# A change to a kernel

A Trainium2 kernel in raw Bass. Each change is traced through the code before it is run; then its result is given, and at the end why.

## The inputs

From the reference program:

~~~python
D_MODEL = 1024
BATCH = 1
SEQ = 1024
DEPTH = 1
DEC_BATCH = 8
DEC_SEQ = 1
PAST_LEN = 8192
PAGE_SIZE = 128
D_ATTN = D_MODEL // 2
D_CONV = D_MODEL // 2
N_HEADS = 8
HEAD_DIM = D_ATTN // N_HEADS
N_KV_HEADS = N_HEADS
N_IDX_HEADS = 8
IDX_DIM = 64
TOPK_MAX = 256
CONV_W = 31
N_BUCKETS = 32
MAX_DISTANCE = 128
Q_BLOCK = 128
EPS = 1e-6
D_IN_PROJ = 2 * D_ATTN + 2 * N_KV_HEADS * HEAD_DIM + N_IDX_HEADS * IDX_DIM + IDX_DIM + N_IDX_HEADS + 3 * D_CONV
kernel_name = "hymba_dsa_conformer_decode_step"
_drawn_inputs = setup_inputs
def setup_inputs(seed: int = 0) -> dict:
    key = jax.random.key(seed)
    ks = jax.random.split(key, 20)
    n_pages = PAST_LEN // PAGE_SIZE
    n_phys = (DEC_BATCH * n_pages * 5) // 4
    nrm = jax.random.normal
    f32 = jnp.float32
    x_prompt = nrm(ks[0], (BATCH, SEQ, D_MODEL), f32)
    x_sample = nrm(ks[1], (DEC_BATCH, DEC_SEQ, D_MODEL), f32)
    cache_k = nrm(ks[2], (DEPTH, n_phys, PAGE_SIZE, N_KV_HEADS, HEAD_DIM), f32)
    cache_v = nrm(ks[3], (DEPTH, n_phys, PAGE_SIZE, N_KV_HEADS, HEAD_DIM), f32)
    cache_k_idx = nrm(ks[4], (DEPTH, n_phys, PAGE_SIZE, IDX_DIM), f32)
    state_conv = 0.5 * nrm(ks[5], (DEPTH, DEC_BATCH, CONV_W - 1, D_CONV), f32)
    page_table = jax.random.permutation(ks[6], n_phys)[:DEC_BATCH * n_pages].reshape(DEC_BATCH, n_pages).astype(jnp.int32)
    rel_bias = 0.5 * nrm(ks[7], (N_BUCKETS, N_HEADS), f32)
    norm_g = 1.0 + 0.05 * nrm(ks[8], (DEPTH, D_MODEL), f32)
    w_in = nrm(ks[9], (DEPTH, D_MODEL, D_IN_PROJ), f32) * (D_MODEL ** -0.5)
    q_norm_g = 1.0 + 0.05 * nrm(ks[10], (DEPTH, HEAD_DIM), f32)
    k_norm_g = 1.0 + 0.05 * nrm(ks[11], (DEPTH, HEAD_DIM), f32)
    dw_w = nrm(ks[12], (DEPTH, CONV_W, D_CONV), f32) * (CONV_W ** -0.5)
    dw_b = 0.02 * nrm(ks[13], (DEPTH, D_CONV), f32)
    ln_g = 1.0 + 0.05 * nrm(ks[14], (DEPTH, D_CONV), f32)
    ln_b = 0.02 * nrm(ks[15], (DEPTH, D_CONV), f32)
    w_out = nrm(ks[16], (DEPTH, D_ATTN + D_CONV, D_MODEL), f32) * ((D_ATTN + D_CONV) ** -0.5)
    return {'x_prompt': x_prompt, 'x_sample': x_sample, 'cache_k': cache_k, 'cache_v': cache_v,
            'cache_k_idx': cache_k_idx, 'state_conv': state_conv, 'page_table': page_table,
            'rel_bias': rel_bias, 'norm_g': norm_g, 'w_in': w_in, 'q_norm_g': q_norm_g,
            'k_norm_g': k_norm_g, 'dw_w': dw_w, 'dw_b': dw_b, 'ln_g': ln_g, 'ln_b': ln_b,
            'w_out': w_out}
def setup_inputs(seed=0):
    import zlib
    import numpy as np
    out = dict(_drawn_inputs(seed))
    spreads = {}
    factors = {'rel_bias': 3.054, 'q_norm_g': 8.0, 'dw_b': 5.588, 'ln_g': 3.714, 'ln_b': 8.0}
    for name, (base, spread) in spreads.items():
        noise = np.random.default_rng([zlib.crc32(name.encode()), seed]).standard_normal(out[name].shape)
        drawn = base * np.exp(spread * noise) if base else spread * noise
        out[name] = jnp.asarray(drawn.astype(out[name].dtype))
    for name, factor in factors.items():
        out[name] = (out[name] * factor).astype(out[name].dtype)
    return out
~~~

## The kernel

This version passes the check below. Parts that the changes do not touch are left out, as marked.

~~~python
import concourse.bass as bass
from concourse import mybir
F32 = mybir.dt.float32
BF16 = mybir.dt.bfloat16
U16 = mybir.dt.uint16
U32 = mybir.dt.uint32
I32 = mybir.dt.int32
ALU = mybir.AluOpType
ACT = mybir.ActivationFunctionType
AXX = mybir.AxisListType.X
P = 128
D = 1024
KC = D // P
SEQ = 1024
NT = SEQ // P
NB = 8
ROWS = SEQ + NB
H = 8
# ... lines 19 to 21 left out
PAST = 8192
PAGE = 128
NPAGE = PAST // PAGE
SEGS = 16
SEG = PAST // SEGS
CW = 31
# ... lines 28 to 37 left out
def bucket_edges():
# ... lines 39 to 43 left out
    b = np.where(n < 16, n, np.minimum(large, NBK - 1))
    return b, [int(np.argmax(b >= m)) for m in range(NBK)]
def constants():
# ... lines 47 to 50 left out
    parts["mean"] = np.full((P, P), 1.0 / DA)
# ... lines 52 to 54 left out
    parts["segbase"] = ((p % SEGS) * SEG)[:, None]
# ... lines 56 to 99 left out
        before = [(self.ds[u], self.n[u]) for u in self.units if self.n[u] and self.units[u] & self.units[unit]]
# ... lines 101 to 103 left out
    def full(self, tag):
        u, n = self.at[tag]
        return self.fs[u], n
# ... lines 107 to 113 left out
def build(nc, offs, x_prompt, x_sample, cache_k, cache_v, cache_ki, state_conv, page_table, rel_bias, norm_g,
# ... lines 115 to 120 left out
    def region(nbytes):
        o = at[0]
        at[0] += (nbytes + 31) // 32 * 32
        return o
# ... lines 125 to 129 left out
    def sb(name, shape, dt, off=None):
        return nc.alloc_sbuf_tensor_at(name, shape, dt, offset=region(nbytes(shape, dt)) if off is None else off)
    rXT = region(KC * ROWS * 4)
    rW = region(2 * KC * 512 * 4)
    rQK = region(2 * 4 * SEQ * 4)
    rV = region(NT * 512 * 4)
    rQI = region(4 * SEQ * 4)
    rGC = region(4 * SEQ * 4)
    rU = region(4 * (CW - 1 + SEQ) * 4)
    rSC = region(4480 * 4)
    rKI = region(SEQ * 4)
    rTP = region(H * BAND * 4)
    rKV = region(8256)
# ... lines 143 to 168 left out
    stN = sb("stN", [120, 2, 512], F32, rGC + 8192)
# ... lines 170 to 175 left out
    conv = uT[:, :, CW - 1:CW - 1 + SEQ]
# ... lines 177 to 187 left out
    junk = sb("junk", [P, SEQ], BF16, rKV + 4096)
    srow = sb("srow", [NB, 512], F32, rKV + 6176)
    KVr = sb("KVr", [P, 3, 512], F32, rKV)
    dE = sb("dE", [P, SEG + 1], F32, rQK)
    dC = sb("dC", [P, SEG + 1], F32, rQK + 2080)
    dM = sb("dM", [P, SEG + 1], F32, rQK + 4160)
    OH = sb("OH", [P, 2, TOPK], F32, rQK + 6240)
    OA = sb("OA", [P, TOPK], F32, rQK + 8288)
    iota = sb("iota", [P, TOPK], F32, rQK + 9312)
    rbB = sb("rbB", [P, NBK, H], F32, rQK + 10336)
    ge = sb("ge", [P, 16, NBK + 1], F32, rQK)
    ohb = sb("ohb", [P, 16, NBK], F32, rQK + 2144)
    pv3 = sb("pv3", [P, 16, NBK], F32, rQK + 11360)
    Pm = sb("Pm", [P, 3, 1024], F32, rXT)
    PTs = sb("PTs", [P, 4, 1024], F32, rXT + 12288)
    prod = sb("prod", [P, 512], F32, rXT + 28672)
    stP = sb("stP", [P, 240], F32, rXT + 30720)
    Pn = sb("Pn", [P, 2, NB, 32], F32, rXT + 28672)
    LG = sb("LG", [P, 2, NB, H], F32, rXT + 31680)
    kat = [rKI]
    def sk(name, shape, dt):
        o = kat[0]
        kat[0] += (nbytes(shape, dt) + 31) // 32 * 32
        assert kat[0] <= rKI + SEQ * 4
        return sb(name, shape, dt, o)
# ... lines 213 to 223 stand in the diff
        a, n = offs[k]
        return Cc[0:rows, a:a + n]
    ident = const("ident")
    rb = sb("rb", [NBK, H], F32)
    rb0 = sb("rb0", [NB, H], F32)
    gqB = sb("gqB", [P, 2, HD], F32)
    ss = sb("ss", [P, 16], F32)
    rst = sb("rst", [P, 16], F32)
    rtm = sb("rtm", [P, 16], F32)
    nss = sb("nss", [P, 8], F32)
    nrs = sb("nrs", [P, 8], F32)
    ntm = sb("ntm", [P, 8], F32)
    wI = sb("wI", [P, NT, 8], F32)
    sT = sb("sT", [P, 4, 4, NB], F32)
    sx = sb("sx", [P, 4, NB], F32)
    wS = sb("wS", [NB, 8], F32)
    sn = sb("sn", [NB, 16], F32)
    ptN = sb("ptN", [P, 4], I32)
    pageI = sb("pageI", [P, 4], I32)
    pageF = sb("pageF", [P, 4], F32)
    pidx = sb("pidx", [P, 8, 4], U32)
    PTf = sb("PTf", [P, 5], F32)
    chw = sb("chw", [P, 4, CW + 3], F32)
    thr = sb("thr", [P, 8], U32)
    cand = sb("cand", [P, 8], U32)
# ... lines 249 to 267 left out
    cS = sk("cS", [P, 4, NB], F32)
    cSq = sk("cSq", [P, 4, NB], F32)
    rS = sk("rS", [P, 2, NB], F32)
    sums = sk("sums", [P, NT * H], F32)
    mn = sk("mn", [P, 4], F32)
# ... lines 273 to 283 left out
    plan = PsumPlan(nc, units)
# ... lines 285 to 339 left out
    st_in = sem("st_in")
    made = {n: sem(n) for n in (
        "equals_counted", "chosen_counted", "rank_selectors", "cache_rows", "own_key_flags", "key_bias", "decode_u", "decode_conv", "own_logit",
        "logits", "logit_max", "logits_exp", "probs", "probs_cleared", "own_value", "row_masked", "row_scales", "keys_used")}
# ... lines 344 to 347 left out
    at_ready = sem("at_ready")
    row_sums = sem("row_sums")
    lnc = sem("ln_centered")
    lnq = sem("ln_squared")
    lnn = sem("ln_normed")
    lna = sem("ln_act")
    mixc_done = sem("mixc_done")
    x_again = [sem(f"x_again{i}") for i in range(2)]
    y_out = [sem(f"y_out{i}") for i in range(2)]
    NORMED = [("k", t) for t in range(NT + 1)] + [("q", t) for t in list(range(NT - 1, -1, -1)) + [NT]]
    ROW_GROUPS = ["qi", "v"]
    THIRD = ROWS // 3
    PIECES = 12
    QI_PIECES = [2, 5, 8, 11, 0, 1, 3, 4, 6, 7, 9, 10]
    def piece_rows(m):
        a = m % 3 * THIRD
        return a, min(THIRD, SEQ - a)
    RANKED = [(b, tl) for tl in range(2) for par in range(2) for b in range(par, NB, 2)]
    STEPS = [(i, h) for i in range(NT - 1, -1, -1) for h in range(H)]
    INDEX_STEPS = [(i, h) for i in range(2, NT) for h in range(H)]
    DURING_SEARCH = [("v", m) for m in range(9)] + [("ga", m) for m in range(PIECES)] + [("gc", m) for m in range(PIECES)]
    BITS = 31
    ACT_BLOCKS = (7, 6, 4, 2)
    DVE_BLOCKS = (5, 3)
# ... lines 372 to 378 stand in the diff
    Y_ADD = [Y_FROM + (8 * u + 7) // Y_RATE + 1 for u in range(YEARLY)]
    def cached_before(n):
        return min(8, (n + 1) // 5)
    def evacuated_after(r):
        return min(len(DURING_SEARCH), (r + 1) * 33 // 32)
    def zn_stored(n):
        return 16 * sum(1 for j in range(n % 2, n + 1, 2) if NORMED[j][0] == "k")
    block = nc.Block()
    block.__enter__()
    @block.tensor
    def _(pe):
        seen = {}
        def wait(s, v):
            if seen.get(s.name, 0) < v:
                seen[s.name] = v
                pe.wait_ge(s, v)
        def begin(tag, unit):
            for s, v in plan.take(tag, unit):
                wait(s, v)
            return pt(tag)
        def mm(out, lhsT, rhs, start=True, stop=True):
            return nc.tensor.matmul(out, lhsT, rhs, start=start, stop=stop)
        def tr(out, in_, n=P):
            return nc.tensor.transpose(out, in_, ident[0:n, 0:n])
        wait(const_in, 16)
        for t in range(NT):
            wait(x_normed, t + 1)
            for half in range(2):
                o = begin(("xt", t, half), f"b{(2 * t + half) % 4}")
# ... lines 408 to 411 left out
        o = begin(("xt", NT, 0), "b4")
# ... lines 413 to 416 left out
        o = begin("chw", "b5")
# ... lines 418 to 421 left out
        def natural(g, t):
# ... lines 423 to 427 left out
            rows = P if t < NT else NB
            o = begin(("z", g, t), f"b{ring[0] % 4}")
            ring[0] += 1
            for k in range(KC):
                last = mm(o[0:rows, 0:n], xT[:, k, t * P:t * P + rows], W[:, gi % 2, k, 0:n], k == 0, k == KC - 1)
            last.then_inc(plan.fill_sem(("z", g, t)), 1)
        def transposed(g, m):
# ... lines 435 to 437 left out
            o = begin(("zt", g, m), f"b{ring[0] % 4}")
# ... lines 439 to 442 left out
        def back_to_rows(g):
            for m in range(2, PIECES, 3):
                wait(*plan.drained(("zt", g, m)))
            o = begin(("z", g, NT), f"b{ring[0] % 4}")
# ... lines 447 to 450 left out
        def ki_transpose(t):
            wait(*plan.drained(("z", "kw", t)))
            o = begin(("kt", t), f"b{4 + t % 2}")
# ... lines 454 to 460 left out
        o = begin("tp", "b4")
        mm(o[0:H, 0:FW], rb[0:NBK, 0:H], oneh[:, :]).then_inc(plan.fill_sem("tp"), 1)
        def last_rows(c):
            wait(u_done, 3 * c + 3)
            o = begin("cp", "b6") if c == 0 else pt("cp")
# ... lines 466 to 473 left out
        def index_operands():
            wait(srow_done, 1)
            o = begin("Qb", "b4")
# ... lines 477 to 484 left out
            o = begin("Wb", "b5")
            mm(o[:, 0:16], wrep[:].rearrange("b a h -> b (a h)"), const("selpb", NB)).then_inc(plan.fill_sem("Wb"), 1)
        def own_score():
            wait(snew_ready, 1)
            o = begin("sn", "b6")
            mm(o[:, 0:1], selnew[:, :], sn[:, 8:9]).then_inc(plan.fill_sem("sn"), 1)
        for j, m in enumerate(QI_PIECES):
# ... lines 492 to 496 left out
            if j == 5:
                wait(made["decode_u"], 1)
                o = begin("urow", "b7")
# ... lines 500 to 506 left out
        def weigh(n):
            wait(drelu_done, n + 1)
            wait(*plan.drained("Wb"))
            o = begin(("dw", n), "b7")
            mm(o[0:16, :], Wb[:, n // 2].rearrange("p a b -> p (a b)"), drelu[:, n % 2, :]).then_inc(plan.fill_sem(("dw", n)), 1)
        def cached(n):
            wait(qb_ready, 1)
            o = begin(("ds", n), f"b{4 + n % 2}")
# ... lines 515 to 529 left out
        for n, (i, h) in enumerate(INDEX_STEPS):
            wait(qz_ready, n + 1)
            begin(("ix", i, h), ("SA", "SB")[n % 2])
# ... lines 533 to 547 left out
        def equal_before():
            wait(made["equals_counted"], 1)
            o = begin("eqoff", "b6")
            mm(o[:, 0:1], const("strict"), dC[:, SEG:SEG + 1]).then_inc(plan.fill_sem("eqoff"), 1)
        def chosen_before():
            wait(made["chosen_counted"], 1)
            o = begin("off", "b7")
            mm(o[:, 0:1], const("strict"), dC[:, SEG:SEG + 1]).then_inc(plan.fill_sem("off"), 1)
        def rank_row(s):
# ... lines 557 to 559 left out
            o = begin(("gr", s), f"b{6 + s % 2}")
            mm(o[:, :], OH[r:r + 32, b % 2, tl * P:(tl + 1) * P], dM[r:r + 32, 0:SEG]).then_inc(plan.fill_sem(("gr", s)), 1)
        def rank_pages(q):
            o = begin(("pages", q), f"b{6 + q % 2}")
# ... lines 564 to 568 left out
        def norm_transpose(n):
# ... lines 570 to 573 left out
            o = begin(("tr", g, t), f"b{4 + n % 2}")
# ... lines 575 to 577 left out
        def mean_of(tag, c_ap, n, unit, stat):
            o = begin((stat, tag), unit)
            for c in range(4):
                last = mm(o[:, 0:n], const("mean"), c_ap[:, c], c == 0, c == 3)
            last.then_inc(plan.fill_sem((stat, tag)), 1)
        def sl(half):
            return slice(half * 512, (half + 1) * 512)
        def row_variances(half):
            wait(lnq, half + 1)
            o = begin(("vc", half), f"b{6 + half}")
            for j in range(4):
                for c in range(4):
                    last = mm(o[:, j:j + 1], lnsq[:, c, j * P:(j + 1) * P], const("mean")[:, 0:1], c == 0, c == 3)
            last.then_inc(plan.fill_sem(("vc", half)), 1)
        def spread_rows(half):
            wait(made["row_scales"], 1)
            o = begin(("rs", half), f"b{6 + half}")
# ... lines 595 to 598 left out
        for n, (g, t) in enumerate(NORMED):
# ... lines 600 to 612 left out
            if n == 11:
                wait(taps_done, NTAP)
                mean_of(0, conv[:, :, sl(0)], 512, "b6", "mn")
                mean_of(1, conv[:, :, sl(1)], 512, "b7", "mn")
# ... lines 617 to 624 left out
        def t_unit():
            tcount[0] += 1
            return f"b{4 + tcount[0] % 2}"
        def scores(p):
            i, h = STEPS[2 * p]
# ... lines 630 to 634 left out
            for e in range(2):
                begin(("S", 2 * p + e), units_[e])
# ... lines 637 to 644 left out
        def probs_transpose(n, grp):
            i, h = STEPS[n]
            wait(exp_done, n + 1)
            o = begin(("pt", n, grp), t_unit())
            for kb in range(grp, min(grp + 4, i + 1)):
                last = tr(o[:, (kb - grp) * P:(kb - grp + 1) * P], Pm[:, n % 3, kb * P:(kb + 1) * P])
            last.then_inc(plan.fill_sem(("pt", n, grp)), 1)
        def values(p):
            i, h = STEPS[2 * p]
            if h == 0:
                begin(("o", i), "b6")
            o = pt(("o", i))[:, h // 2 * P:(h // 2 + 1) * P]
            for kb in range(i + 1):
                for e in range(2):
                    n = 2 * p + e
                    if kb % 4 == 0:
                        wait(*plan.drained(("pt", n, kb)))
                    last = mm(o[64 * e:64 * e + 64, :], V[:, kb, (h + e) * HD:(h + e + 1) * HD], PTs[:, n % 4, kb * P:(kb + 1) * P],
                              kb == 0, kb == i)
            if h == H - 2:
                last.then_inc(plan.fill_sem(("o", i)), 1)
            else:
                last.then_inc(pv_done, 1)
        def spread_sums(j):
            wait(row_sums, j + 1)
            o = begin(("rr", NT - 1 - j), t_unit())
            for h in range(H):
                r = 64 * (h % 2)
                last = mm(o[r:r + 64, h // 2 * P:(h // 2 + 1) * P], rs8[:, h:h + 1].broadcast_to([P, HD]), ident)
# ... lines 674 to 718 stand in the diff
                q = V_AT.index(n)
                half, tl = q // 2, q % 2
                if tl == 0:
                    wait(*plan.drained("pT"))
                    begin(("pv", half), "b7")
                o = pt(("pv", half))
                for g in range(4):
                    wait(vv_in[g], 16 * (q + 1))
# ... lines 727 to 733 stand in the diff
                for c in range(4):
                    for half in range(2):
                        last = mm(o[:, c * NB + 4 * half:c * NB + 4 * half + 4], zsr[:, 2, c * P:(c + 1) * P],
                                  ident[0:NB, 4 * half:4 * half + 4], True, False)
                        last = mm(o[:, c * NB + 4 * half:c * NB + 4 * half + 4], mk[:, half, c * P:(c + 1) * P],
                                  const("quad"), False, True)
                last.then_inc(plan.fill_sem("mixa"), 1)
        wo = W[:].rearrange("p a k n -> p (a k n)").rearrange("p (k n) -> p k n", n=D)
        def project(u, k, unit):
            t, half = Y[u]
            rows = P if t < NT else NB
            if k == 0:
                wait(wout_in, 16)
                wait(mixc_done, 3 if t == NT else 2)
                wait(*(plan.drained("mixa") if t == NT else (at_ready, NT - t)))
                begin(("y", u), unit)
            if t == NT:
                m = mixS[:, k, :]
            elif k < 4:
                m = qT[:, k, t * P:(t + 1) * P]
            else:
                m = conv[:, k - 4, t * P:(t + 1) * P]
            last = mm(pt(("y", u))[0:rows, :], m, wo[:, k, sl(half)], k == 0, k == KC - 1)
            if k == KC - 1:
                last.then_inc(plan.fill_sem(("y", u)), 1)
        PAIRS = len(STEPS) // 2
# ... lines 760 to 765 stand in the diff
                        probs_transpose(n, grp)
            if p >= 2:
                values(p - 2)
            for n in (2 * p, 2 * p + 1):
                decode_piece(n)
                for q in range(Y_RATE * (n - Y_FROM), Y_RATE * (n - Y_FROM + 1)):
                    if 0 <= q < KC * YEARLY:
                        project(q // KC, q % KC, f"b{1 + 2 * (q // KC % 2)}")
            if p % 4 == 1 and p > 4:
                spread_sums(p // 4 - 1)
        for u in range(YEARLY, len(Y)):
            for k in range(KC):
                project(u, k, f"b{u % 4}")
    @block.scalar
    def _(act):
        def copy(out, in_, tag, scale=1.0, func=ACT.Copy):
            act.wait_ge(*plan.full(tag))
            nc.scalar.activation(out, in_, func, scale=scale).then_inc(plan.drain_sem(tag), 1)
        def x_out(t):
            for half in range(2):
                copy(xT[:, 4 * half:4 * half + 4, t * P:(t + 1) * P], pt(("xt", t, half)).rearrange("p (k n) -> p k n", k=4), ("xt", t, half))
        act.wait_ge(cleared, 1)
        for t in range(NT + 1):
            act.wait_ge(x_in[t], 16)
            src = xn[:, t, :] if t < NT else xs[:, :]
# ... lines 791 to 840 left out
        for j, m in enumerate(QI_PIECES):
# ... lines 842 to 879 left out
        for n, (i, h) in enumerate(INDEX_STEPS):
# ... lines 881 to 907 left out
        for r in range(BITS + 1):
            act.wait_ge(cand_ready, r + 1)
            for j, i in enumerate(ACT_BLOCKS):
# ... lines 911 to 931 left out
        def squares(n, c_ap, sq_ap):
# ... lines 933 to 935 left out
            last.then_inc(lnq, 1)
# ... lines 937 to 941 left out
        def half_of(n):
            return conv[:, :, n * 512:(n + 1) * 512]
        for n, (g, t) in enumerate(NORMED):
# ... lines 945 to 951 left out
            if n >= 3:
                norm_out(n - 3)
            if n == 10:
                squares(0, half_of(0), lnsq)
            if n == 13:
                act.wait_ge(*plan.full(("vc", 0)))
                squares(1, half_of(1), lnsq)
        for n in range(len(NORMED) - 3, len(NORMED)):
            norm_out(n)
        def exps(n):
            i, h = STEPS[n]
            L = (i + 1) * P
            act.wait_ge(*plan.drained(("S", n)))
            nc.scalar.activation(Pm[:, n % 3, 0:L], Pm[:, n % 3, 0:L], ACT.Exp, bias=mn[:, n % 4:n % 4 + 1], scale=-1.0,
                                 accum_out=sums[:, n:n + 1]).then_inc(exp_done, 1)
        def probs_out(n):
            i, h = STEPS[n]
            for grp in range(0, i + 1, 4):
                w = min(4, i + 1 - grp) * P
                if n >= 4:
                    p = n // 2 - 2
                    if p % 4 == 3:
                        act.wait_ge(*plan.full(("o", STEPS[2 * p][0])))
                    else:
# ... lines 976 to 992 stand in the diff
            if n >= 2:
                probs_out(n - 2)
            if n < len(STEPS):
                exps(n)
            if 2 <= n < 4:
                silus(n - 2, half_of(n - 2))
            decode_piece(n)
    @block.vector
    def _(v):
        steps = [0]
        vec = nc.vector
        def link(ins):
            steps[0] += 1
            ins.then_inc(chain_s, 1)
            v.wait_ge(chain_s, steps[0])
        def rsqrt(y, a, t):
            link(vec.tensor_scalar(y.bitcast(U32), a.bitcast(U32), 1, None, ALU.logical_shift_right))
            link(vec.tensor_scalar(y.bitcast(I32), y.bitcast(I32), -1.0, float(0x5f3759df), ALU.mult, ALU.add))
            for _ in range(3):
                link(vec.scalar_tensor_tensor(t, a, -0.5, y, ALU.mult, ALU.mult))
                link(vec.tensor_tensor(t, t, y, ALU.mult))
                link(vec.scalar_tensor_tensor(y, t, 1.5, y, ALU.add, ALU.mult))
        vec.memset(ss[:], 1.0).then_inc(cleared, 1)
        link(vec.memset(Qb[:].rearrange("p a b c d -> p (a b c d)"), 0.0))
        for j, i in enumerate(ACT_BLOCKS):
# ... lines 1018 to 1044 left out
        def taps(lo, hi):
            for m in range(lo, hi):
# ... lines 1047 to 1057 left out
                else:
# ... lines 1059 to 1064 left out
                    ins = vec.scalar_tensor_tensor(conv[:, c, :] if j == CW - 1 else acc_, src, chw[:, c, j:j + 1], acc_, ALU.mult, ALU.add)
# ... lines 1066 to 1094 left out
        vec.tensor_tensor(SD[:, SEG:SEG + 1], pt("sn")[:, 0:1], const("negcol"), ALU.add).then_inc(plan.drain_sem("sn"), 1)
        taps(NTAP - 12, NTAP)
        done = 0
        for n, (i, h) in enumerate(INDEX_STEPS):
# ... lines 1099 to 1109 left out
        rows = [sc(i) for i in ACT_BLOCKS + DVE_BLOCKS] + [SD[:, :]]
# ... lines 1111 to 1115 left out
        def count(op, against, first):
            for j in range(first, 7):
                s = rows[j]
# ... lines 1119 to 1166 left out
        def mask(j):
            s = rows[j]
# ... lines 1169 to 1178 left out
        link(vec.tensor_scalar(dE[:], SD[:], th(6), None, ALU.is_equal))
        vec.tensor_tensor_scan(dC[:], dE[:], dE[:], 0.0, ALU.add, ALU.max).then_inc(made["equals_counted"], 1)
        def chosen():
# ... lines 1182 to 1185 left out
            link(vec.scalar_tensor_tensor(dM[:], SD[:], th(6), dE[:], ALU.is_gt, ALU.add))
            vec.tensor_tensor_scan(dC[:], dM[:], dM[:], 0.0, ALU.add, ALU.max).then_inc(made["chosen_counted"], 1)
        pos = ix[:, 0, :]
        def ranks():
# ... lines 1190 to 1195 left out
            link(vec.scalar_tensor_tensor(OA[:], iota[:], dM[:, SEG:SEG + 1], OA[:], ALU.is_lt, ALU.mult))
# ... lines 1197 to 1211 left out
        def addresses():
# ... lines 1213 to 1215 left out
            link(vec.tensor_scalar(col, pos, float(SEG - 1), None, ALU.min))
# ... lines 1217 to 1227 left out
            link(vec.tensor_scalar(isnew, pos, float(SEG), None, ALU.is_ge))
# ... lines 1229 to 1239 left out
        def norm(n):
# ... lines 1241 to 1258 left out
            dst = zq[:, :].rearrange("p (h d) -> p h d", h=H) if (g, t) == ("q", NT) else o
            vec.tensor_tensor(dst, o, gain, ALU.mult).then_inc(zn_ready, 1)
        def center(n, tag, c_ap, w):
            v.wait_ge(*plan.full(("mn", tag)))
            m = pt(("mn", tag))[:, 0:w].unsqueeze(1).broadcast_to([P, 4, w])
            vec.tensor_tensor(c_ap, c_ap, m, ALU.subtract).then_inc(plan.drain_sem(("mn", tag)), 1)
            v.wait_ge(*plan.drained(("mn", tag)))
            vec.memset(dsc[:, 5:6], 0.0).then_inc(lnc, 1)
        def spread(tag, c_ap, w, r, t):
            v.wait_ge(*plan.full(("vr", tag)))
            vp = pt(("vr", tag))[:, 0:w]
            link(vec.tensor_scalar(vp, vp, EPS, None, ALU.add))
            rsqrt(r, vp, t)
            vec.tensor_tensor(c_ap, c_ap, r.unsqueeze(1).broadcast_to([P, 4, w]), ALU.mult).then_inc(plan.drain_sem(("vr", tag)), 1)
            v.wait_ge(*plan.drained(("vr", tag)))
            vec.memset(dsc[:, 6:7], 0.0).then_inc(lnn, 1)
        def gate(n, c_ap, g_ap, out):
# ... lines 1276 to 1279 left out
        for n in range(len(NORMED)):
# ... lines 1281 to 1291 left out
                pages(2 * (n - 6))
                pages(2 * (n - 6) + 1)
            if n == 7:
                addresses()
            if n == 8:
                for h in range(H):
                    key_bias(h)
            if n == 9:
                center(0, 0, half_of(conv, 0), 512)
                center(1, 1, half_of(conv, 1), 512)
            if n == 14:
                for half in range(2):
                    tag = ("vc", half)
                    v.wait_ge(*plan.full(tag))
                    vec.tensor_scalar(ss[:, 4 * half:4 * half + 4], pt(tag)[:, 0:4], EPS, None, ALU.add).then_inc(plan.drain_sem(tag), 1)
                    v.wait_ge(*plan.drained(tag))
                rsqrt(rst[:, 0:8], ss[:, 0:8], rtm[:, 0:8])
                vec.memset(dsc[:, 4:5], 0.0).then_inc(made["row_scales"], 1)
        def decode_piece(n):
            if n == 11:
                v.wait_ge(zs_in, 16 * 2)
                v.wait_ge(zn_ready, len(NORMED))
                link(vec.memset(s64[:], 0.0))
                link(vec.tensor_tensor(zsr[:, 3, :], zq[:, :], zsr[:, 1, :], ALU.mult))
# ... lines 1316 to 1325 stand in the diff
                    link(vec.reduce_sum(cS[:, c, :], sp, AXX))
                    link(vec.scalar_tensor_tensor(cS[:, c, :], sT[:, 1, c, :], chw[:, c, CW - 1:CW], cS[:, c, :], ALU.mult, ALU.add))
# ... lines 1328 to 1343 stand in the diff
                vec.tensor_tensor(prod[:], KVr[:, r % 3, :], pt(("qb", b)), ALU.mult).then_inc(made["keys_used"], 1)
                v.wait_ge(made["keys_used"], r + 1)
                last = vec.reduce_sum(LG[:, tl, b, :], prod[:].rearrange("p (h d) -> p h d", h=H), AXX)
                if tl == 1:
                    last.then_inc(plan.drain_sem(("qb", b)), 1)
# ... lines 1349 to 1369 stand in the diff
                link(vec.tensor_scalar(s64[:, 7:8], s64[:, 0:1], -1.0, 1.0, ALU.mult, ALU.add))
                link(vec.tensor_tensor(own, own, s64[:, 7:8], ALU.mult))
# ... lines 1372 to 1385 stand in the diff
                vr = zsr[:, 2, :].rearrange("p (h d) -> p h d", h=H)
                vec.tensor_tensor(vr, vr, pn8[:, 8:16].unsqueeze(2).broadcast_to([NB, H, HD]), ALU.mult).then_inc(made["own_value"], 1)
            if n in (V_AT[1] + 1, V_AT[3] + 1):
                half = n // V_AT[3]
                v.wait_ge(*plan.drained(("st", 1)))
                v.wait_ge(*plan.full(("pv", half)))
                vec.tensor_tensor(mk[:, half, :].rearrange("p (h d) -> p h d", h=H), pt(("pv", half)).rearrange("p (h d) -> p h d", h=H),
# ... lines 1393 to 1399 stand in the diff
        def invert_sums(j):
            v.wait_ge(exp_done, (j + 1) * H)
            vec.reciprocal(rs8[:], sums[:, j * H:(j + 1) * H]).then_inc(row_sums, 1)
        def attn_out(j):
            i = NT - 1 - j
            g = gaT[:, :, i * P:(i + 1) * P]
            v.wait_ge(*plan.full(("rr", i)))
            vec.tensor_tensor(g, g, pt(("rr", i)).rearrange("p (c n) -> p c n", c=4), ALU.mult).then_inc(plan.drain_sem(("rr", i)), 1)
            v.wait_ge(*plan.full(("o", i)))
            v.wait_ge(*plan.drained(("rr", i)))
            vec.tensor_tensor(qT[:, :, i * P:(i + 1) * P], g, pt(("o", i)).rearrange("p (c n) -> p c n", c=4), ALU.mult).then_inc(plan.drain_sem(("o", i)), 1)
            v.wait_ge(*plan.drained(("o", i)))
            vec.memset(dsc[:, 3:4], 0.0).then_inc(at_ready, 1)
        def scale_rows(half):
            c_ap = half_of(conv, half)
            v.wait_ge(*plan.full(("rs", half)))
            vec.tensor_tensor(c_ap, c_ap, pt(("rs", half)).unsqueeze(1).broadcast_to([P, 4, 512]), ALU.mult) \
                .then_inc(plan.drain_sem(("rs", half)), 1)
            v.wait_ge(*plan.drained(("rs", half)))
            vec.memset(dsc[:, 6:7], 0.0).then_inc(lnn, 1)
        def residual(u):
            t, half = Y[u]
            r = P if t < NT else NB
            v.wait_ge(x_again[u % 2], 16 * (u // 2 + 1))
            v.wait_ge(*plan.full(("y", u)))
            vec.tensor_tensor(resid[u % 2][0:r, :], resid[u % 2][0:r, :], pt(("y", u))[0:r, :], ALU.add).then_inc(plan.drain_sem(("y", u)), 1)
        for m in range(PIECES - 4, PIECES):
            v.wait_ge(*plan.drained(("zt", "gc", m)))
# ... lines 1428 to 1434 stand in the diff
            if h == 2 and n >= H:
                invert_sums(n // H - 1)
            if h == 4 and n >= H:
                attn_out(n // H - 1)
            v.wait_ge(*plan.full(("S", n)))
            s = pair_of(("S", n), L)
            link(vec.tensor_tensor(s[:, L - bw:L], s[:, L - bw:L], TP[:, h, BAND - bw:BAND], ALU.subtract))
            if n >= 3:
                i3 = STEPS[n - 3][0]
# ... lines 1444 to 1449 stand in the diff
                half = (n - 4) // 2
                gate(half, half_of(conv, half), half_of(gcT, half), half_of(conv, half))
# ... lines 1452 to 1457 stand in the diff
            residual(u)
    @block.gpsimd
    def _(g):
        pool = nc.gpsimd
        pool.memset(qz[:].rearrange("p a b n -> p (a b n)"), 0.0).then_inc(pool_step, 1)
        pool.memset(uT[:, :, 0:CW - 1], 0.0).then_inc(uzero_done, 1)
        g.wait_ge(pidx_ready, 1)
        pages_ap = cache_ki.rearrange("a n (c k) d -> (a n c) (k d)", c=8)
        def load_cached(n):
            for ch in range(4 * n, 4 * n + 4):
                if n == 0:
                    for t in range(NT):
                        for half in range(2):
                            g.wait_ge(*plan.full(("xt", t, half)))
                else:
                    g.wait_ge(ct_ready, ch - 3)
                pool.indirect_dma_start(out=cin[:, ch % 4, :], out_offset=None, in_=pages_ap,
                                        in_offset=bass.IndirectOffsetOnAxis(ap=pidx[:, ch % 8, ch // 8:ch // 8 + 1], axis=0),
                                        bounds_check=NPHYS * 8 - 1, oob_is_err=False).then_inc(cin_in[ch % 4], 16)
        def loaded(n):
            for k in range(4):
                g.wait_ge(cin_in[k], 16 * n)
        load_cached(0)
        load_cached(1)
# ... lines 1482 to 1526 left out
    def _(sp):
# ... lines 1528 to 1543 left out
        for j, src in enumerate((dw_w[0], dw_b, ln_g, ln_b)):
# ... lines 1545 to 1583 left out
        sp.dma_start(SD[:, 0:SEG], scd.rearrange("(p n) -> p n", n=SEG)).then_inc(sd_in, 16)
# ... lines 1585 to 1596 left out
        for n, (g, t) in enumerate(NORMED):
            if g == "k":
                sp.wait_ge(zn_ready, n + 1)
                src = zN[0:P if t < NT else NB, n % 2, :]
                if t < NT:
                    dst = k_p[0, 0, t * P:(t + 1) * P].rearrange("t h d -> t (h d)")
                else:
                    dst = k_s[0, :, 0].rearrange("b h d -> b (h d)")
                sp.dma_start(dst, src).then_inc(zn_out[n % 2], 16)
        sp.wait_ge(*plan.full(("z", "q", NT)))
        sp.dma_start(W[:].rearrange("p a k n -> p (a k n)").rearrange("p (k n) -> p k n", n=D), w_out[0].rearrange("(k p) n -> p k n", p=P)).then_inc(wout_in, 16)
        keep(conv_s[0, :, 0:CW - 2, :], state_conv[0, :, 1:CW - 1, :])
        sp.wait_ge(zn_out[0], zn_stored(16))
        sp.wait_ge(zn_out[1], zn_stored(17))
        sp.wait_ge(mixc_done, 2)
        sp.wait_ge(srow_out, 16)
        sp.dma_start(zsr[:, 1, :], k_s[0, :, 0].rearrange("b h d -> b (h d)")).then_inc(zs_in, 16)
        sp.dma_start(zsr[:, 2, :], v_s[0, :, 0].rearrange("b h d -> b (h d)")).then_inc(zs_in, 16)
        for half in range(2):
            sp.dma_start(stN[:, half, :], state_conv[0, 4 * half:4 * half + 4].rearrange("b w c -> (b w) c")).then_inc(st_in, 16)
        sp.wait_ge(at_ready, 2)
        def load_again(u):
            t, half = Y[u]
            cs = slice(half * 512, (half + 1) * 512)
            if t == NT:
# ... lines 1622 to 1629 stand in the diff
            cs = slice(half * 512, (half + 1) * 512)
            sp.wait_ge(*plan.drained(("y", u)))
            r = P if t < NT else NB
            dst = y_p[0, t * P:(t + 1) * P, cs] if t < NT else y_s[:, 0, cs]
            sp.dma_start(dst, resid[u % 2][0:r, :]).then_inc(y_out[u % 2], 16)
            if u + 2 < len(Y):
                sp.wait_ge(y_out[u % 2], 16 * (u // 2 + 1))
                load_again(u + 2)
        for k in range(2):
            sp.wait_ge(y_out[k], 16 * (len(Y) // 2))
        sp.wait_ge(store, 16 * nstore[0])
    block.__exit__(None, None, None)
INS = ["x_prompt", "x_sample", "cache_k", "cache_v", "cache_k_idx", "state_conv", "page_table", "rel_bias", "norm_g", "w_in",
       "q_norm_g", "k_norm_g", "dw_w", "dw_b", "ln_g", "ln_b", "w_out"]
OUTS = [(1, SEQ, D), (NB, 1, D), (1, 1, SEQ, H, HD), (1, 1, SEQ, H, HD), (1, 1, SEQ, HD), (1, 1, CW - 1, 512),
        (1, NB, 1, H, HD), (1, NB, 1, H, HD), (1, NB, 1, HD), (1, NB, CW - 1, 512)]
def kernel(**inputs):
    import numpy as np
    import concourse.bacc as bacc
    from concourse.bass_utils import run_bass_kernel_spmd
    nc = bacc.Bacc("TRN2", target_bir_lowering=False, num_devices=1)
    arrays, args = {}, []
    for name in INS:
        a = np.ascontiguousarray(inputs[name])
        arrays[f"in_{name}"] = a
# ... lines 1655 to 1658 left out
    for i, shape in enumerate(OUTS):
# ... lines 1660 to 1663 left out
~~~

## The check

Each version is built for the chip and then run in the instruction-level simulator with its race detector on. The run must end, and the outputs must be finite and agree with the reference within bounds. A version can fail by a data race, a semaphore race, a deadlock, NaN or inf, wrong values, a read of memory that it has not written, or a refusal by the build. The simulator fills memory that was never written with NaN and refuses most reads of bytes that still belong to an earlier tile.

## Change 1, to the kernel above

~~~diff
--- before.py
+++ after.py
@@ -213,11 +213,12 @@
     rQZ = region(4 * P * 4)
     qz = sb("qz", [P, 2, 2, P], F32, rQZ)
     resid = [sb("resid0", [P, 512], F32, rQZ), sb("resid1", [P, 512], F32, rKV + 6144)]
-    zq = sb("zq", [NB, 512], F32, rQZ)
     vrow = sb("vrow", [P, 512], F32, rSC + 12800)
     vslot = [KVr[:, 0, :], KVr[:, 1, :], KVr[:, 2, :], vrow[:, :]]
     mcum = sb("mcum", [P, SEQ], U16, rQZ)
-    SD = sb("SD", [P, SEG + 1], F32)
+    rSD = region((SEG + 1) * 4)
+    SD = sb("SD", [P, SEG + 1], F32, rSD)
+    zq = sb("zq", [NB, 512], F32, rSD)
     NC = offs["selnew"][0]
     Cc = sb("Cc", [P, NC], F32)
     def const(k, rows=P):
@@ -372,7 +373,11 @@
     NA = len(ACT_BLOCKS)
     DVE_CHUNKS = [0, 1, 2, 3]
     NTAP = len(DVE_CHUNKS) * CW
-    V_AT = [37, 41, 45, 49]
+    K_FROM = 2
+    AT = {"state": 16, "conv": 19, "mean": 21, "squares": 22, "variance": 25, "spread": 25, "silu": 26, "gate": 28,
+          "own_flag": 28, "own_logit": 32, "logits": 33, "rows": 34, "exp": 36, "probs": 37, "columns": 38, "own_prob": 39,
+          "own_value": 40, "mix": 57}
+    V_AT = [42, 46, 50, 54]
     Y = [(t, half) for t in list(range(NT - 1, 0, -1)) + [NT, 0] for half in range(2)]
     YEARLY = 8
     Y_FROM, Y_RATE = 34, 2
@@ -674,45 +679,47 @@
             last.then_inc(plan.fill_sem(("rr", NT - 1 - j)), 1)
         def small_transposes(tag, src, sem_v, n_in, width):
             wait(*sem_v)
-            o = begin(tag, "b7")
+            o = begin(tag, t_unit())
             for c in range(4):
                 last = tr(o[:, c * width:(c + 1) * width], src[:, c * P:(c + 1) * P], n_in)
             last.then_inc(plan.fill_sem(tag), 1)
-        def decode_piece(n):
-            if n in (18, 19):
-                small_transposes(("st", n - 18), stN[:, n - 18, :], (st_in, 32), 120, 120)
-            if n == 23:
-                wait(made["decode_conv"], 1)
-                mean_of("s", cS, NB, "b7", "mn")
-            if n == 25:
-                wait(lnq, 3)
-                mean_of("s", cSq, NB, "b7", "vr")
-            if 2 <= n < 18 and n % 2 == 0:
-                b = n // 2 - 1
+        def query_rows(n):
+            r = (n - K_FROM) // 2
+            if 0 <= r < 16 and r % 2 == 0:
+                b = r // 2
                 wait(zn_ready, len(NORMED))
                 o = begin(("qb", b), "b7")
                 mm(o[:, :], ident[0:NB, b:b + 1].broadcast_to([NB, P]), zq[:, :]).then_inc(plan.fill_sem(("qb", b)), 1)
-            if n == 27:
+        def decode_piece(n):
+            if 0 <= n - AT["state"] < 2:
+                small_transposes(("st", n - AT["state"]), stN[:, n - AT["state"], :], (st_in, 32), 120, 120)
+            if n == AT["mean"]:
+                wait(made["decode_conv"], 1)
+                mean_of("s", cS, NB, "b7", "mn")
+            if n == AT["variance"]:
+                wait(lnq, 3)
+                mean_of("s", cSq, NB, "b7", "vr")
+            if n == AT["own_flag"]:
                 wait(made["own_key_flags"], 1)
                 o = begin("isn", "b7")
                 mm(o[0:64, 0:1], isn8[:].rearrange("p a h -> p (a h)"), const("e127")).then_inc(plan.fill_sem("isn"), 1)
-            if n == 28:
+            if n == AT["own_logit"]:
                 wait(made["own_logit"], 1)
                 o = begin("ln", "b7")
                 mm(o[0:64, 0:8], const("s64", NB), pn8[:, 0:8]).then_inc(plan.fill_sem("ln"), 1)
-            if n == 30:
+            if n == AT["rows"]:
                 wait(made["logits"], 1)
                 o = begin("lt", "b7")
                 for tl in range(2):
                     last = tr(o[0:64, tl * P:(tl + 1) * P], LG[:, tl].rearrange("p b h -> p (b h)"))
                 last.then_inc(plan.fill_sem("lt"), 1)
-            if n == 34:
+            if n == AT["columns"]:
                 wait(made["probs"], 1)
                 o = begin("pT", "b7")
                 for tl in range(2):
                     last = tr(o[:, tl * 64:(tl + 1) * 64], LT[:, tl * P:(tl + 1) * P], 64)
                 last.then_inc(plan.fill_sem("pT"), 1)
-            if n == 35:
+            if n == AT["own_prob"]:
                 o = begin("pn", "b7")
                 mm(o[0:NB, 0:8], const("s64t", 64), s64[:, 8:16]).then_inc(plan.fill_sem("pn"), 1)
             if n in V_AT:
@@ -727,7 +734,7 @@
                 for g in range(4):
                     last = mm(o[32 * g:32 * g + 32, :], Pn[:, tl, 4 * half + g, :], vslot[g], tl == 0, tl == 1)
                 last.then_inc(plan.fill_sem(("pv", half)) if tl == 1 else v_used, 1)
-            if n == 52:
+            if n == AT["mix"]:
                 wait(made["own_value"], 1)
                 wait(made["row_masked"], 2)
                 o = begin("mixa", "b7")
@@ -760,6 +767,7 @@
         for p in range(PAIRS + 2):
             if p < PAIRS:
                 scores(p)
+                query_rows(2 * p)
             if 1 <= p <= PAIRS:
                 for n in (2 * p - 2, 2 * p - 1):
                     for grp in range(0, STEPS[n][0] + 1, 4):
@@ -976,17 +984,16 @@
                         act.wait_ge(pv_done, p - p // 4 + 1)
                 copy(PTs[:, n % 4, grp * P:grp * P + w], pt(("pt", n, grp))[:, 0:w], ("pt", n, grp))
         def decode_piece(n):
-            if n in (19, 20):
-                half = n - 19
+            for half in range(2 if n == AT["state"] + 1 else 0):
                 copy(stT[:, :, half * 120:(half + 1) * 120], pt(("st", half))[:, 0:480].rearrange("p (c r) -> p c r", c=4), ("st", half))
-            if n == 24:
+            if n == AT["squares"]:
                 squares(2, cS, cSq)
-            if n == 27:
+            if n == AT["silu"]:
                 silus(2, cS)
-            if n == 32:
+            if n == AT["exp"]:
                 act.wait_ge(made["logit_max"], 1)
                 nc.scalar.activation(LT[:, :], LT[:, :], ACT.Exp, bias=s64[:, 3:4], accum_out=s64[:, 4:5]).then_inc(made["logits_exp"], 1)
-            if n == 35:
+            if n == AT["columns"] + 1:
                 act.wait_ge(made["probs_cleared"], 1)
                 copy(Pn[:, :, :, 0:H], pt("pT")[:, 0:P].rearrange("p (t b h) -> p t b h", t=2, b=NB), "pT")
         for n in range(len(STEPS) + 2):
@@ -1316,10 +1323,10 @@
                 v.wait_ge(own_bias_in, 16)
                 link(vec.reduce_sum(pn8[:, 0:8], zsr[:, 3, :].rearrange("p (h d) -> p h d", h=H), AXX))
                 vec.scalar_tensor_tensor(pn8[:, 0:8], pn8[:, 0:8], HD ** -0.5, rb0[:, :], ALU.mult, ALU.add).then_inc(made["own_logit"], 1)
-            if n in (21, 22):
+            if 0 <= n - AT["conv"] < 2:
                 for half in range(2):
                     v.wait_ge(*plan.drained(("st", half)))
-                for c in (0, 1) if n == 21 else (2, 3):
+                for c in (0, 1) if n == AT["conv"] else (2, 3):
                     sp = stP[:].rearrange("p (b w) -> p b w", b=NB)
                     link(vec.tensor_tensor(sp, stT[:, c, :].rearrange("p (b w) -> p b w", b=NB),
                                            chw[:, c, 0:CW - 1].unsqueeze(1).broadcast_to([P, NB, CW - 1]), ALU.mult))
@@ -1328,16 +1335,16 @@
                     last = vec.tensor_scalar(cS[:, c, :], cS[:, c, :], chw[:, c, CW:CW + 1], None, ALU.add)
                     if c < 3:
                         link(last)
-                if n == 22:
+                if n == AT["conv"] + 1:
                     last.then_inc(made["decode_conv"], 1)
-            if n == 23:
+            if n == AT["mean"]:
                 center(2, "s", cS[:], NB)
-            if n == 26:
+            if n == AT["spread"]:
                 spread("s", cS[:], NB, rS[:, 0, :], rS[:, 1, :])
-            if n == 28:
+            if n == AT["gate"]:
                 gate(2, cS[:], sT[:, 3], mixS[:, 4:8, :])
-            if 2 <= n < 18:
-                r = n - 2
+            if n % 2 == 0 and 0 <= n - K_FROM < 32:
+                r = (n - K_FROM) // 2
                 b, tl = r // 2, r % 2
                 v.wait_ge(*plan.full(("qb", b)))
                 v.wait_ge(kv_in[r % 3], 16 * (r // 3 + 1))
@@ -1349,21 +1356,22 @@
                     v.wait_ge(*plan.drained(("qb", b)))
                 else:
                     link(last)
-            if n == 18:
+            if n == AT["logits"]:
                 vec.memset(Pn[:].rearrange("p t b h -> p (t b h)"), 0.0).then_inc(made["probs_cleared"], 1)
-            if n == 27:
+            if n == AT["logits"]:
                 vec.scalar_tensor_tensor(LG[:].rearrange("p t b h -> p (t b h)"), LG[:].rearrange("p t b h -> p (t b h)"), HD ** -0.5,
                                          LB[:].rearrange("p t b h -> p (t b h)"), ALU.mult, ALU.add).then_inc(made["logits"], 1)
+            if n == AT["own_flag"] + 1:
                 v.wait_ge(*plan.full("isn"))
                 vec.tensor_copy(s64[:, 0:1], pt("isn")[0:64, 0:1]).then_inc(plan.drain_sem("isn"), 1)
-            if n == 28:
+            if n == AT["own_logit"]:
                 v.wait_ge(*plan.full("ln"))
                 v.wait_ge(*plan.drained("isn"))
                 vec.tensor_tensor(s64[:, 16:24], pt("ln")[0:64, 0:8], const("i64h", 64), ALU.mult).then_inc(plan.drain_sem("ln"), 1)
                 v.wait_ge(*plan.drained("ln"))
                 link(vec.reduce_sum(s64[:, 1:2], s64[:, 16:24], AXX))
             own = LT[:, TOPK - 1:TOPK]
-            if n == 30:
+            if n == AT["rows"]:
                 v.wait_ge(*plan.full("lt"))
                 vec.tensor_copy(LT[:, :], pt("lt")[0:64, 0:TOPK]).then_inc(plan.drain_sem("lt"), 1)
                 v.wait_ge(*plan.drained("lt"))
@@ -1372,14 +1380,14 @@
                 link(vec.scalar_tensor_tensor(own, s64[:, 1:2], s64[:, 0:1], own, ALU.mult, ALU.add))
                 link(vec.reduce_max(s64[:, 2:3], LT[:, :], AXX))
                 vec.tensor_scalar(s64[:, 3:4], s64[:, 2:3], -1.0, None, ALU.mult).then_inc(made["logit_max"], 1)
-            if n == 33:
+            if n == AT["probs"]:
                 v.wait_ge(made["logits_exp"], 1)
                 link(vec.reciprocal(s64[:, 5:6], s64[:, 4:5]))
                 link(vec.tensor_scalar(LT[:, :], LT[:, :], s64[:, 5:6], None, ALU.mult))
                 link(vec.tensor_tensor(s64[:, 6:7], own, s64[:, 0:1], ALU.mult))
                 link(vec.tensor_tensor(own, own, s64[:, 6:7], ALU.subtract))
                 vec.tensor_scalar(s64[:, 8:16], const("i64h", 64), s64[:, 6:7], None, ALU.mult).then_inc(made["probs"], 1)
-            if n == 36:
+            if n == AT["own_value"]:
                 v.wait_ge(*plan.full("pn"))
                 vec.tensor_copy(pn8[:, 8:16], pt("pn")[0:NB, 0:8]).then_inc(plan.drain_sem("pn"), 1)
                 v.wait_ge(*plan.drained("pn"))
@@ -1393,7 +1401,7 @@
                                   const("head").unsqueeze(2).broadcast_to([P, H, HD]), ALU.mult).then_inc(plan.drain_sem(("pv", half)), 1)
                 v.wait_ge(*plan.drained(("pv", half)))
                 vec.memset(dsc[:, 4:5], 0.0).then_inc(made["row_masked"], 1)
-            if n == 53:
+            if n == AT["mix"] + 1:
                 v.wait_ge(*plan.full("mixa"))
                 vec.tensor_tensor(mixS[:, 0:4, :].rearrange("p c b -> p (c b)"), pt("mixa")[:, 0:32], sT[:, 2].rearrange("p c b -> p (c b)"),
                                   ALU.mult).then_inc(plan.drain_sem("mixa"), 1)
@@ -1428,7 +1436,8 @@
         v.wait_ge(zn_out[0], zn_stored(16))
         v.wait_ge(zn_out[1], zn_stored(17))
         v.wait_ge(tp_in, 16)
-        for n, (i, h) in enumerate(STEPS):
+        def minimum(n):
+            i, h = STEPS[n]
             L = (i + 1) * P
             bw = min(BAND, L)
             m = sc(i) if i >= 2 else (cmask[:, P:2 * P] if i == 0 else cmask)
@@ -1444,6 +1453,7 @@
                 v.wait_ge(*plan.full(("pt", n - 3, i3 // 4 * 4)))
             vec.tensor_tensor_reduce(out=Pm[:, n % 3, 0:L], in0=s, in1=m, scale=1.0, scalar=3.0e38, op0=ALU.add, op1=ALU.min,
                                      accum_out=mn[:, n % 4:n % 4 + 1]).then_inc(plan.drain_sem(("S", n)), 1)
+        def pieces(n):
             if n < 2:
                 scale_rows(n)
             if n in (4, 6):
@@ -1452,6 +1462,11 @@
             decode_piece(n)
             if n in Y_ADD:
                 residual(Y_ADD.index(n))
+        for p in range(len(STEPS) // 2):
+            for n in (2 * p, 2 * p + 1):
+                minimum(n)
+            for n in (2 * p, 2 * p + 1):
+                pieces(n)
         invert_sums(NT - 1)
         attn_out(NT - 1)
         for u in range(sum(1 for a in Y_ADD if a < len(STEPS)), len(Y)):
@@ -1622,8 +1637,6 @@
                 sp.dma_start(resid[u % 2][0:NB, :], x_sample[:, 0, cs]).then_inc(x_again[u % 2], 16)
             else:
                 sp.dma_start(resid[u % 2][:, :], x_prompt[0, t * P:(t + 1) * P, cs]).then_inc(x_again[u % 2], 16)
-        sp.wait_ge(*plan.full(("qb", 7)))
-        sp.wait_ge(made["own_logit"], 1)
         load_again(0)
         load_again(1)
         for u, (t, half) in enumerate(Y):
~~~

### Trace

1. The hunks in order.
 - `zq` moves from `rQZ` to new `rSD`, shared with `SD`. `SD` keeps its size.
 - `AT`, `K_FROM` and a later `V_AT` replace literal step numbers.
 - PE: `small_transposes` goes from b7 to `t_unit()` (b4/b5). `query_rows` is issued right after `scores(p)`; the other pieces are renumbered.
 - ACT: both `st` copies run at n=17; squares, silu, exp and pT copy are renumbered.
 - DVE: key products run at every second n (2 to 32); the rest are renumbered.
 - DVE loop: split into `minimum(2p)`, `minimum(2p+1)`, `pieces(2p)`, `pieces(2p+1)`.
 - SP: waits on full `("qb", 7)` and `own_logit` before `load_again(0)` are gone.

2. Space. `SD` was `[P, 513]` F32, 2052 bytes, padded to 2080; `region((SEG + 1) * 4)` takes the same 2080. `zq` needs 2048 of them. The total does not grow.

3. Does `zq` overwrite a live `SD`? `zq` is written in `norm(17)`, the `("q", NT)` entry, by DVE. The printed `SD` readers are the DVE `count` row, the linked `dE` compare and the linked `dM` compare in `chosen()`. That `dM` feeds the rank matmuls, whose addresses are built at n=7, so it precedes n=17, and `link` waits for completion. PE reads `dM` and `dC`, not `SD`. The DMA into `SD` precedes the search. Closed for every printed line.

4. Do the removed SP waits expose anything? `resid0` occupies `rQZ`, whose tenants are now `qz` and `mcum`, both finished before the attention steps. `resid1` starts at rKV+6144, exactly where `KVr` (3*2048 bytes) ends, so key rows still streaming until n=32 are untouched; `srow` is covered by `srow_out`. `zq`, still read by `qb` 7 at n=30, is now elsewhere. `sp.wait_ge(at_ready, 2)` remains, reached in `attn_out(1)` at n=20, after `decode_piece(11)`. The move makes the removal sound.

5. New DVE order, first trips. p=0: min 0, min 1, `scale_rows(0)`, `scale_rows(1)`. PE p=1: `scores(1)`, then `qb` 0 on b7, which needs `("rs", 1)` drained, done in `pieces(1)`. `minimum(3)` waits for full `("pt", 0, 4)`; PE reaches it after `qb` 0 and ACT's `exps(0)`. The second transpose pair needs ACT `probs_out(0)` at ACT n=2, preceded only by `exps(1)`. The cycle is open.

6. General trip: can `minimum(2p+1)`, waiting for pt(2p-2), block a piece that PE needs earlier? PE before that transpose has run decode pieces up to 2p-1 and `query_rows(2p)`. Each must depend on DVE pieces ≤ 2p-1 only. For `qb` b, issued at 4b+2, the previous drain of `qb` b-1 is at n=4b, one pair earlier. Holds if the other b7 tenants also drain earlier.

7. b7 tenants in PE order:
 - qb4 at 18, drained at 20; `mn s` at 21 waits `decode_conv` (20), drained in `pieces(21)`; qb5 at `query_rows(22)`, drained at 24.
 - `vr s` at 25 waits `lnq` 3 (ACT 22), drained in `pieces(25)`; qb6 at 26, drained at 28.
 - `isn` at PE 28 needs qb6 drained. In DVE `decode_piece(28)` the gate comes first and waits for ACT's silu at 26, then the key product drains qb6. `isn` drains at 29, before qb7 at 30.
 - qb7 drains at n=32 (r=15); `ln` at PE 32 follows. In DVE `decode_piece(32)` the key block stands before the `own_logit` block, so the drain precedes the wait for `ln`.
 - `lt` at 34, `pT` at 38 after `probs` (37), whose `logits_exp` comes from ACT 36 after `logit_max` (34).
 - `pn` at PE 39 needs `pT` drained by ACT at 39. ACT needs pt(37), issued by PE earlier in p=19, and `exps(39)`, whose `minimum(39)` needs pt(36), also earlier. `pn` drains at 40, `pv` 0 starts at 42.
 - `pv` 0 is filled at 46, drained at 47 (47//54 = 0); `pv` 1 begins at 50, filled at 54, drained at 55 (55//54 = 1). `mixa` at 57, read at 58.
 Every drain precedes the next begin.

8. `st` on b4/b5. PE p=8 issues transposes 14 and 15, two groups each, then st0 and st1. These two begins need the groups of 15 drained, by ACT `probs_out(15)` at ACT n=17. At the same n ACT later copies both `st` halves, after `exps(17)`, which needs `minimum(17)`; of the transposes, that waits only for pt(14). Two extra units leave the alternation parity as it was. Drain counts stay ordered because each begin waits for the earlier drains. DVE reads `stT` at 19 and 20 after both drains. `stN` is loaded only after `mixc_done` 2, from `pieces(6)`.

9. `rr` shares b4/b5. `spread_sums(0)` ends PE p=5; it drains in `attn_out(0)` inside `minimum(12)`, which needs S12, issued by `scores(6)` before any further transpose. `minimum(13)` then waits for pt(10). `o` on b6 is drained there too, before `values(4)` begins block 6. No cycle.

10. Buffers. `prod` is rXT+28672 to 30720 and `Pn` the same bytes. The last product is at 32 with a wait on its drain; the `Pn` memset moved to 33. `stP` (30720 to 31680) and `LG` (31680 to 32192) are disjoint from `prod`, so interleaving conv at 19/20 with keys is clean. Consecutive products reuse `prod` only after `link` or `drained`. `Pm[:, n % 3]` is guarded by the pt(n-3) wait; `mn[:, n % 4]` by the same wait, since pt(n-3) implies exp n-3. In a pair the two slots differ.

11. Values. Key order r=0..15 and slots r%3 are unchanged. `s64[:, 0:1]` is copied at 29, after the memset at 11, and `own_logit` waits `drained("isn")`. Y additions sit at 38+4u, after the fills ending at 37+4u.

12. The gpsimd V loads, the placement of `mk`, `LT` and `stT`, and part of `scores` stand in left-out lines. Values and masks only move later; `stT` moves earlier, yet stays behind `st_in`, hence behind both gates. No printed line shows a conflict.

13. Weighing. No fault was found. The riskiest new access is `zq` in the bytes of `SD`, closed by the linked `dM` compare in `chosen()`; the riskiest wait is `isn` between qb6 and qb7, closed by the drains at 28 and 29. The forecast is a pass, with some doubt left for aliases in the unprinted lines.

Verdict before the run: it passes the check (chance of passing: 85 in 100).

### Result

The version passed the check. It also gave the right result on a Trainium2 chip.

## Why change 1 passed

A near version deadlocked:

~~~text
DeadlockException: Deadlock detected!
simulate(): machine quiescent with 15 timeline(s) still parked — deadlock:
  Core 0: PE waits for ACT, ACT waits for PE.
  Core 0: PE is stuck at I-2156 (Matmult, kernel.py:406): psum_drained_b5 (Sem115) is 35 and must be >= 36. ACT I-4057 (Activation, kernel.py:790) would add 1, but ACT is stuck at it; 36 more instructions would add to it.
  Core 0: ACT is stuck at I-4057 (Activation, kernel.py:790): psum_full_b5 (Sem105) is 36 and must be >= 37. PE I-2157 (Matmult, kernel.py:406) would add 1, but comes 1 instruction after I-2156, where PE is stuck; 35 more instructions would add to it.
[cut]
~~~

From that version to this one (the hunks that bear on the fault; 5 others are left out):

~~~diff
--- before.py
+++ after.py
@@ -984,6 +985,5 @@
                 copy(PTs[:, n % 4, grp * P:grp * P + w], pt(("pt", n, grp))[:, 0:w], ("pt", n, grp))
         def decode_piece(n):
-            half = n - 1 - AT["state"]
-            if 0 <= half < 2:
+            for half in range(2 if n == AT["state"] + 1 else 0):
                 copy(stT[:, :, half * 120:(half + 1) * 120], pt(("st", half))[:, 0:480].rearrange("p (c r) -> p c r", c=4), ("st", half))
             if n == AT["squares"]:
~~~

The tightest place is b4/b5, which `small_transposes` now shares with the probability transposes through `t_unit()`. At p=8 PE issues st0 and st1. At p=9 come the groups 0 and 4 of step 16 (i=5), on the same two banks in the same order, so group 4 needs st1 drained. ACT runs `probs_out(n - 2)` before `decode_piece(n)`. `for half in range(2 if n == AT["state"] + 1 else 0)` drains both at n=17, before `probs_out(16)` at n=18.

The near version had `half = n - 1 - AT["state"]`, so st1 was due in `decode_piece(18)`, behind `probs_out(16)`. PE waited for st1's drain, psum_drained_b5 at 35 of 36. ACT waited for group 4, psum_full_b5 at 36 of 37. The message names no tags, but group 4 of i=5 has exactly two transposes, kb 4 and 5, which fits I-2156 blocked and I-2157 carrying the fill increment.

The rule comes from the code: ACT must drain a bank's tiles in the order PE fills them, since `begin` waits for the earlier drain. The simulator's message shows the cycle. The chip run confirms only the passing version; the near version on a chip: not run.

The trace in hindsight. Step 8 decided it: it found that ACT "copies both `st` halves" at n=17. It stopped one tile short: it checked what st0 and st1 wait for, not that group 4 of step 16 waits for st1, nor that `probs_out(16)` stands ahead of `decode_piece(18)`. Order of drain counts alone does not exclude a cycle. Step 13 named the `isn` wait as riskiest; its drains at 28 and 29 recount correctly, but the near failure lay on b5. Steps 3, 4 and 12 lean partly on left-out lines: the search that reads `SD`, the last use of `mcum`, the V loads. The pass and the correct chip result settle those doubts for this schedule.

To carry over. When a tile moves onto a PSUM bank rotation that other tiles share, find the next tile on the same bank and check that the draining engine's program drains the moved tile before it waits for that next one.
